# A change to a kernel

A Trainium2 kernel in Tile. Each change is traced through the code before it is run; then its result is given, and at the end why.

## The inputs

From the reference program:

~~~python
D_MODEL = 2048
BATCH = 1
SEQ = 512
DEPTH = 1
CHUNK = 64
N_BRANCH = 3
EPS = 1e-6
HG_DK = 128
HG_DV = 128
HG_WIDTH = D_MODEL // 2
HG_HEADS = HG_WIDTH // HG_DK
HG_VWIDTH = HG_HEADS * HG_DV
S5_WIDTH = D_MODEL // 2
S5_GROUP = 16
S5_GROUPS = S5_WIDTH // S5_GROUP
S5_STATE = 64
FOX_DH = 128
FOX_WIDTH = D_MODEL // 2
FOX_HEADS = FOX_WIDTH // FOX_DH
Q_BLOCK = 128
IN_SIZES = (HG_WIDTH, HG_WIDTH, HG_VWIDTH, HG_VWIDTH,
            S5_WIDTH, S5_WIDTH,
            FOX_WIDTH, FOX_WIDTH, FOX_WIDTH, FOX_HEADS, FOX_WIDTH,
            N_BRANCH * D_MODEL)
IN_WIDTH = sum(IN_SIZES)
kernel_name = 'hybrid_hgrn2_s5_fox_gated_merge'
_drawn_inputs = setup_inputs
def setup_inputs(seed: int = 0) -> dict:
    key = jax.random.key(seed)
    ks = jax.random.split(key, 24)
    f32 = jnp.float32
    nrm = lambda k, shape, s: jax.random.normal(k, shape, f32) * s
    n_idx = jnp.arange(S5_STATE, dtype=f32)
    return {
        'x': nrm(ks[0], (BATCH, SEQ, D_MODEL), 1.0),
        'norm_g': 1.0 + nrm(ks[1], (DEPTH, D_MODEL), 0.02),
        'w_in': nrm(ks[2], (DEPTH, D_MODEL, IN_WIDTH), D_MODEL ** -0.5),
        'b_gate': nrm(ks[3], (DEPTH, N_BRANCH * D_MODEL), 0.02),
        'fox_bf': jax.random.uniform(ks[4], (DEPTH, FOX_HEADS), f32, 1.0, 4.0),
        'hg_lb': nrm(ks[5], (DEPTH, HG_WIDTH), 0.1),
        'hg_norm_g': 1.0 + nrm(ks[6], (DEPTH, HG_VWIDTH), 0.02),
        's5_a_re': -0.5 + nrm(ks[7], (DEPTH, S5_GROUPS, S5_STATE), 0.01),
        's5_a_im': math.pi * n_idx + nrm(ks[8], (DEPTH, S5_GROUPS, S5_STATE), 0.01),
        's5_log_dt': jax.random.uniform(ks[9], (DEPTH, S5_GROUPS), f32, math.log(1e-3), math.log(1e-1)),
        's5_b_re': nrm(ks[10], (DEPTH, S5_GROUPS, S5_STATE, S5_GROUP), (2 * S5_GROUP) ** -0.5),
        's5_b_im': nrm(ks[11], (DEPTH, S5_GROUPS, S5_STATE, S5_GROUP), (2 * S5_GROUP) ** -0.5),
        's5_c_re': nrm(ks[12], (DEPTH, S5_GROUPS, S5_GROUP, S5_STATE), (2 * S5_STATE) ** -0.5),
        's5_c_im': nrm(ks[13], (DEPTH, S5_GROUPS, S5_GROUP, S5_STATE), (2 * S5_STATE) ** -0.5),
        's5_d': nrm(ks[14], (DEPTH, S5_WIDTH), 1.0),
        's5_w_glu': nrm(ks[15], (DEPTH, S5_WIDTH, 2 * S5_WIDTH), S5_WIDTH ** -0.5),
        'w_br_a': nrm(ks[16], (DEPTH, HG_VWIDTH, D_MODEL), HG_VWIDTH ** -0.5),
        'w_br_b': nrm(ks[17], (DEPTH, S5_WIDTH, D_MODEL), S5_WIDTH ** -0.5),
        'w_br_c': nrm(ks[18], (DEPTH, FOX_WIDTH, D_MODEL), FOX_WIDTH ** -0.5),
        'w_out': nrm(ks[19], (DEPTH, D_MODEL, D_MODEL), D_MODEL ** -0.5),
        'final_g': 1.0 + nrm(ks[20], (D_MODEL,), 0.02),
    }
def setup_inputs(seed=0):
    import zlib
    import numpy as np
    out = dict(_drawn_inputs(seed))
    spreads = {}
    factors = {'norm_g': 3.586,
     'b_gate': 8.0,
     'hg_norm_g': 24.294,
     's5_a_re': 64.0,
     's5_a_im': 64.0,
     's5_log_dt': 64.0,
     's5_b_re': 64.0,
     's5_b_im': 64.0,
     's5_c_re': 64.0,
     's5_c_im': 64.0,
     'final_g': 8.252}
    for name, (base, spread) in spreads.items():
        noise = np.random.default_rng([zlib.crc32(name.encode()), seed]).standard_normal(out[name].shape)
        drawn = base * np.exp(spread * noise) if base else spread * noise
        out[name] = __import__('jax').numpy.asarray(drawn.astype(out[name].dtype))
    for name, factor in factors.items():
        out[name] = (out[name] * factor).astype(out[name].dtype)
    return out
~~~

## The kernel

This version passes the check below. Parts that the changes do not touch are left out, as marked.

~~~python
import math
from contextlib import ExitStack
import concourse.bass as bass
import concourse.tile as tile
from concourse import mybir
from concourse._compat import with_exitstack
F32 = mybir.dt.float32
F32R = mybir.dt.float32r
BF16 = mybir.dt.bfloat16
I32 = mybir.dt.int32
U8 = mybir.dt.uint8
AF = mybir.ActivationFunctionType
ALU = mybir.AluOpType
MULT, ADD, SUB, MAX, MIN = ALU.mult, ALU.add, ALU.subtract, ALU.max, ALU.min
P = 128
T = 512
NT = T // P
D = 2048
KD = D // P
W = 1024
KW = W // P
H = 8
EPS = 1e-6
CHUNK = 64
NCH = T // CHUNK
LEVELS = (1, 2, 4, 8, 16, 32, 64)
NPAIR = 32
QP = 4
NQ = NPAIR // QP
L = 4
NC = T // L
AHEAD = 300
NEG = -1.0e30
MAGIC = 12582912.0
# ... lines 35 to 40 left out
PI_CLAMP = 3.1415925
GELU_S = math.sqrt(2.0 / math.pi)
@with_exitstack
def hybrid_kernel(ctx: ExitStack, tc: tile.TileContext, a: dict, out: bass.AP, dbg=None):
    nc = tc.nc
    V, S, G, TE = nc.vector, nc.scalar, nc.gpsimd, nc.tensor
    tt, ts, stt = V.tensor_tensor, V.tensor_scalar, V.scalar_tensor_tensor
    const = ctx.enter_context(tc.tile_pool(name="const", bufs=1))
    wp = ctx.enter_context(tc.tile_pool(name="wp", bufs=2))
    ps = ctx.enter_context(tc.tile_pool(name="ps", bufs=4, space=bass.MemoryType.PSUM))
    sm = ctx.enter_context(tc.tile_pool(name="sm", bufs=4, space=bass.MemoryType.PSUM))
    def acc(name):
        return ps.tile([P, 512], F32, tag="acc", name=name)
    def small(name):
        return sm.tile([P, 512], F32, tag="small", name=name)
    def load_const(key, shape, dt=F32, pool=const):
        t = pool.tile(shape, dt, name=key + "_t")
        nc.gpsimd.dma_start(t, a[key])
        return t
    def split(src, hi, lo):
        S.copy(hi, src)
        tt(lo, src, hi.bitcast(F32), SUB)
    def stream(key, g, k0, nk, n, dst=None):
        with tc.high_priority(offset=AHEAD):
            raw = wp.tile([P, nk, n], F32, tag="wraw", name="wraw", bufs=3)
            nc.sync.dma_start(raw, a[key][g][:, k0 * n:(k0 + nk) * n].rearrange("p (k n) -> p k n", k=nk))
            if dst is None:
                hi = wp.tile([P, nk, n], F32R, tag="whi", name="whi", bufs=2)
                lo = wp.tile([P, nk, n], F32R, tag="wlo", name="wlo", bufs=2)
            else:
                hi, lo = dst
            split(raw, hi, lo)
        return hi, lo
    def mm3(o, wh, wl, mh, ml, first, last, swap=False):
        if swap:
            wh, wl, mh, ml = mh, ml, wh, wl
        for i, (l_, r_) in enumerate(((wh, mh), (wh, ml), (wl, mh))):
            TE.matmul(o, l_, r_, start=first and i == 0, stop=last and i == 2)
    def proj_cm(key, g, nk_all, mh, ml, mk=acc, n=256):
        step = 1024 // n
        outs = [mk(f"{key}{g}_{c}") for c in range(n // P)]
        for k0 in range(0, nk_all, step):
            hi, lo = stream(key, g, k0, step, n)
            for c, o in enumerate(outs):
                cs = slice(c * P, (c + 1) * P)
                for k in range(step):
                    mm3(o, hi[:, k, cs], lo[:, k, cs], mh(k0 + k), ml(k0 + k),
                        k0 + k == 0, k0 + k == nk_all - 1)
        return outs
    def proj_tm(key, g, nk_all, sh, sl, n, mk=acc, step=4):
        outs = [mk(f"{key}{g}_{t}") for t in range(NT)]
        for k0 in range(0, nk_all, step):
            hi, lo = stream(key, g, k0, step, n)
            for t, o in enumerate(outs):
                for k in range(step):
                    mm3(o[:, :n], hi[:, k, :], lo[:, k, :], sh(k0 + k, t), sl(k0 + k, t),
                        k0 + k == 0, k0 + k == nk_all - 1, swap=True)
        return outs
    def rsqrt(pool, o, x, n):
        r = pool.tile([P, n], F32, tag="rsq_r", name="rsq_r")
        t = pool.tile([P, n], F32, tag="rsq_t", name="rsq_t")
        S.activation(r, x, AF.Ln)
        S.activation(r, r, AF.Exp, scale=-0.5)
        tt(t, r, r, MULT)
        tt(t, t, x, MULT)
        ts(t, t, -0.5, 1.5, MULT, ADD)
        tt(o, r, t, MULT)
    def cmul(o_r, o_i, a_r, a_i, b_r, b_i, t1, t2):
        tt(t1, a_r, b_r, MULT)
        tt(t2, a_i, b_i, MULT)
        tt(o_r, t1, t2, SUB)
        tt(t1, a_r, b_i, MULT)
        tt(t2, a_i, b_r, MULT)
        tt(o_i, t1, t2, ADD)
    def use_ln_exp():
        tc.keep_in_program_order(S.preload_act_table_set("natural_log_exp_and_others"))
    ident = const.tile([P, P], F32, name="ident")
    nc.scalar.dma_start(ident, a["c_ident"])
    use_ln_exp()
    hp = ctx.enter_context(tc.tile_pool(name="hp", bufs=1))
    hT_hi = hp.tile([P, KD, T], F32R, tag="h0", name="hT_hi")
    hT_lo = hp.tile([P, KD, T], F32R, tag="h1", name="hT_lo")
    with tc.tile_pool(name="xp", bufs=2) as xp:
        ng = xp.tile([P, D], F32, name="ng", bufs=1)
        nc.scalar.dma_start(ng, a["norm_g"].partition_broadcast(P))
        for t in range(NT):
            xt = xp.tile([P, D], F32, tag="xt", name="xt")
            nc.sync.dma_start(xt, a["x"][t * P:(t + 1) * P, :])
            sq = xp.tile([P, D], F32, tag="sq", name="sq", bufs=1)
            ss = xp.tile([P, 1], F32, tag="ss", name="ss")
            S.activation(sq, xt, AF.Square, accum_out=ss)
            ts(ss, ss, 1.0 / D, EPS, MULT, ADD)
            rs = xp.tile([P, 1], F32, tag="rs", name="rs")
            rsqrt(xp, rs, ss, 1)
            stt(xt, xt, rs, ng, MULT, MULT)
            for q in range(KD // 4):
                pt = small("pt")
                for i in range(4):
                    TE.transpose(pt[:, i * P:(i + 1) * P], xt[:, (4 * q + i) * P:(4 * q + i + 1) * P], ident)
                src = pt.rearrange("p (a b) -> p a b", a=4)
                split(src, hT_hi[:, 4 * q:4 * q + 4, t * P:(t + 1) * P],
                      hT_lo[:, 4 * q:4 * q + 4, t * P:(t + 1) * P])
    hT_hi_s = hT_hi.rearrange("p k (c s) -> p k c s", s=L)
    hT_lo_s = hT_lo.rearrange("p k (c s) -> p k c s", s=L)
    def hh(k):
        return hT_hi[:, k, :]
    def hl(k):
        return hT_lo[:, k, :]
    def hth(k, t):
        return hT_hi[:, k, t * P:(t + 1) * P]
    def htl(k, t):
        return hT_lo[:, k, t * P:(t + 1) * P]
    def s5_gen(sp, y_s):
        N = NPAIR
        def tl(nm, shape=None, **kw):
            return sp.tile(shape or [P, N], F32, name=nm, **kw)
        Z = [tl(f"Z{i}", [P, QP, L, 2, 16]) for i in range(2)]
        CA = [tl(f"CA{i}", [P, QP, L + 1, 2, 16]) for i in range(2)]
        TZ = tl("TZ", [P, QP, L, 32])
        EX = [tl(f"EX{i}", [P, QP, NC + 1]) for i in range(2)]
# ... lines 161 to 167 left out
        n_, r_, p_, t_ = tl("n_"), tl("r_"), tl("p_"), tl("t_")
        k_ = sp.tile([P, N], I32, name="k_")
# ... lines 170 to 184 left out
        dt_, mag, ang = tl("dt_"), tl("mag"), tl("ang")
        exp_exact(dt_, ld)
        tt(mag, ar, dt_, MULT)
        exp_exact(mag, mag)
        tt(ang, ai, dt_, MULT)
        ts(n_, ang, 1.0 / (2 * math.pi), MAGIC, MULT, ADD)
        ts(n_, n_, MAGIC, None, SUB)
        for c in (TWO_PI_1, TWO_PI_2, TWO_PI_3):
            stt(ang, n_, -c, ang, MULT, ADD)
        ts(ang, ang, -PI_CLAMP, PI_CLAMP, MAX, MIN)
        sn, cs = tl("sn"), tl("cs")
        S.activation(sn, ang, AF.Sin)
        stt(ang, ang, -1.0, ang, MULT, MIN)
        ts(ang, ang, math.pi / 2, None, ADD)
        S.activation(cs, ang, AF.Sin)
        pw_r, pw_i = tl("pw_r", [P, 5, N]), tl("pw_i", [P, 5, N])
        V.memset(pw_r[:, 0, :], 1.0)
        V.memset(pw_i[:, 0, :], 0.0)
# ... lines 203 to 208 left out
        r4 = tl("r4")
# ... lines 210 to 225 left out
        NU = 7
        u_r, u_i = tl("u_r", [P, NU, N]), tl("u_i", [P, NU, N])
        w_r, w_i, v_r, v_i = tl("w_r"), tl("w_i"), tl("v_r"), tl("v_i")
        def unit(o_r, o_i, x_r, x_i):
            tt(t1, x_r, x_r, MULT)
            tt(t2, x_i, x_i, MULT)
            tt(t1, t1, t2, ADD)
            ts(t1, t1, -0.5, 1.5, MULT, ADD)
            tt(o_r, x_r, t1, MULT)
            tt(o_i, x_i, t1, MULT)
        unit(v_r, v_i, cs, sn)
        cmul(w_r, w_i, v_r, v_i, v_r, v_i, t1, t2)
        unit(v_r, v_i, w_r, w_i)
        for m in range(NU):
            cmul(w_r, w_i, v_r, v_i, v_r, v_i, t1, t2)
            unit(u_r[:, m, :], u_i[:, m, :], w_r, w_i)
            v_r, v_i = u_r[:, m, :], u_i[:, m, :]
        yield
        utok = None
        for q in range(NQ):
            js = slice(q * QP, (q + 1) * QP)
            if q % 2 == 0:
                us = proj_tm("w_su", q // 2, KD, lambda k, t: hT_hi_s[:, k, :, t],
                             lambda k, t: hT_lo_s[:, k, :, t], 256)
                utok = tl("utok", [P, 2 * QP, L, 32])
                for t in range(L):
                    S.copy(utok[:, :, L - 1 - t, :], us[t][:, :256].rearrange("p (j c) -> p j c", c=32))
            bc_in = tl("bc_in", [P, 4, QP, 16], bufs=2)
            nc.gpsimd.dma_start(bc_in, a["s5_bc"][q].rearrange("p (i j c) -> p i j c", i=4, j=QP))
            bB_r, bB_i = tl("bB_r", [P, QP, 16]), tl("bB_i", [P, QP, 16])
            TA, TB = tl("TA", [P, QP, NC]), tl("TB", [P, QP, NC])
            ta, tb = (t_.rearrange("p j n -> p (j n)")[:, :QP * 80].rearrange("p (j s c) -> p j s c", j=QP, c=16)
                      for t_ in (TA, TB))
            bc = [P, QP, 16]
            cmul(bB_r, bB_i, zr[:, js].unsqueeze(2).to_broadcast(bc), zi[:, js].unsqueeze(2).to_broadcast(bc),
                 bc_in[:, 0], bc_in[:, 1], ta[:, :, 0, :], tb[:, :, 0, :])
            for kind, (dst, x_r, x_i) in enumerate(((Z, bB_r, bB_i), (CA, bc_in[:, 2], bc_in[:, 3]))):
# ... lines 263 to 278 left out
                for g2 in range(2):
                    hs = slice(g2 * 64, g2 * 64 + 64)
                    tt(dst[1][hs, :, :, g2, :], ta_[hs], tb_[hs], SUB if kind else ADD)
            VIN = [tl(f"VIN{i}", [P, QP, P]) for i in range(2)]
            for i in range(2):
                pt = small("s5pt")
                for j in range(QP):
                    TE.transpose(pt[:, j * P:(j + 1) * P],
                                 Z[i][:, j].rearrange("p s g c -> p (s g c)"), ident)
                S.copy(VIN[i], pt.rearrange("p (j n) -> p j n", j=QP))
            pk = small("s5pk")
            for j in range(QP):
                for i in range(2):
                    TE.matmul(pk[:32, j * P:(j + 1) * P], Z[i][:, j, 0].rearrange("p g c -> p (g c)"),
                              CA[i][:, j, 0:L].rearrange("p s g c -> p (s g c)"), start=i == 0, stop=i == 1)
            pkv = pk[:32].rearrange("p (j s c) -> p j s c", j=QP, s=L)
            dsk = tl("dsk", [32, QP, 32])
            tt(dsk, dcol[:, js].unsqueeze(2).to_broadcast([32, QP, 32]),
               ident[:32, :32].unsqueeze(1).to_broadcast([32, QP, 32]), MULT)
            tt(TZ[96:, :, 0, :], pkv[:, :, 0, :], dsk, ADD)
            V.tensor_copy(TZ[96:, :, 1:L, :], pkv[:, :, 1:L, :])
            for s in range(1, L):
                S.copy(TZ[32 * (L - 1 - s):32 * (L - s), :, s:L, :], TZ[96:, :, 0:L - s, :])
            PH = [tl(f"PH{i}", [P, QP, NC]) for i in range(2)]
            for i in range(2):
                G.memset(PH[i][:, :, 0:1], 1.0 - i)
            for m in range(NU):
                w = 1 << m
                sh = [P, QP, w]
                o = slice(w, 2 * w)
                ur = u_r[:, m, js].unsqueeze(2).to_broadcast(sh)
                ui = u_i[:, m, js].unsqueeze(2).to_broadcast(sh)
                cmul(PH[0][:, :, o], PH[1][:, :, o], PH[0][:, :, 0:w], PH[1][:, :, 0:w], ur, ui,
                     TA[:, :, 0:w], TB[:, :, 0:w])
            R4 = tl("R4", [P, QP, NC])
            G.memset(R4[:, :, 0:1], 0.0)
            V.tensor_copy(R4[:, :, 1:], r4[:, js].unsqueeze(2).to_broadcast([P, QP, NC - 1]))
            U = tl("U", [P, QP, NC])
            pu = small("s5pu")
            c0 = (q % 2) * QP
            for j in range(QP):
                TE.transpose(pu[:, j * P:(j + 1) * P], utok[:, c0 + j].rearrange("p s c -> p (s c)"), ident)
            S.copy(U, pu.rearrange("p (j n) -> p j n", j=QP))
            pv = [small("s5pv"), small("s5pv")]
            for i in range(2):
                for j in range(QP):
                    TE.matmul(pv[i][:, j * P:(j + 1) * P], VIN[i][:, j], U[:, j], start=True, stop=True)
            vr, vi = (p.rearrange("p (j n) -> p j n", j=QP) for p in pv)
            WV = [tl(f"WV{i}", [P, QP, NC]) for i in range(2)]
# ... lines 328 to 330 left out
            tt(TA, PH[0], vi, MULT)
            tt(TB, PH[1], vr, MULT)
            tt(WV[1], TA, TB, SUB)
            r4f = R4.rearrange("p j n -> p (j n)")
            for i in range(2):
                wf = WV[i].rearrange("p j n -> p (j n)")
                V.tensor_tensor_scan(wf, r4f, wf, 0.0, MULT, ADD)
            cmul(EX[0][:, :, 1:], EX[1][:, :, 1:], PH[0], PH[1], WV[0], WV[1], TA, TB)
            py = small("s5py")
            for j in range(QP):
                o = py.rearrange("p (t j c) -> p j t c", t=L, j=QP)[:, j]
                TE.matmul(o, U[:, j], TZ[:, j].rearrange("p s c -> p (s c)"), start=True, stop=False)
                for i in range(2):
                    TE.matmul(o, EX[i][:, j, 0:NC], CA[i][:, j, 1:].rearrange("p s g c -> p (s g c)"),
                              start=False, stop=i == 1)
            ga, gb = (t_.rearrange("p j n -> p (j n)") for t_ in (TA, TB))
            S.activation(ga, py, AF.Square)
            ts(ga, ga, 0.044715, 1.0, MULT, ADD)
            tt(ga, ga, py, MULT)
            S.activation(ga, ga, AF.Tanh, scale=GELU_S)
            stt(gb, ga, 1.0, py, ADD, MULT)
            pt = small("s5yt")
            for t in range(L):
                TE.transpose(pt[:, t * P:(t + 1) * P], gb[:, t * P:(t + 1) * P], ident)
            S.activation(y_s[:, q].rearrange("p (c t) -> p t c", t=L),
                         pt.rearrange("p (t c) -> p t c", t=L), AF.Copy, scale=0.5)
            yield
    def fox_gen(fp, c_s):
        tri = load_const("c_tri", [P, P], pool=fp)
        ones = fp.tile([P, P], F32, name="ones")
        V.memset(ones, 1.0)
        cmask = load_const("c_cmask", [P, P], pool=fp)
        cmask_bf = fp.tile([P, P], BF16, name="cmask_bf")
        ident_bf = fp.tile([P, P], BF16, name="ident_bf")
        V.tensor_copy(cmask_bf, cmask)
        V.tensor_copy(ident_bf, ident)
        bf = fp.tile([P, H], F32, name="bf")
        nc.gpsimd.dma_start(bf, a["fox_bf"].partition_broadcast(P))
        scale = float(P) ** -0.5
        for h in range(H):
            p, i = h // 2, h % 2
            if i == 0:
                v_ps = proj_tm("w_fv", p, KD, hth, htl, 258)
                v_s = fp.tile([P, NT, 256], F32, name="v_s")
                fx = fp.tile([P, NT, 2], F32, name="fx")
# ... lines 376 to 378 left out
                ls, z, z2, pl = (fp.tile([P, NT, 2], F32, name=n) for n in ("ls", "lz", "lz2", "lp"))
# ... lines 380 to 391 left out
                lsp = fp.tile([P, NT, 2], F32, name="lsp")
# ... lines 393 to 397 left out
                TE.matmul(pc[:, 0:8], tri, ls.rearrange("p t h -> p (t h)"), start=True, stop=False)
                TE.matmul(pc[:, 0:8], ones, lsp.rearrange("p t h -> p (t h)"), start=False, stop=True)
                ct = fp.tile([P, NT, 2], F32, name="ct")
                V.tensor_copy(ct, pc[:, 0:8].rearrange("p (t h) -> p t h", h=2))
                yield
            q_ps, = proj_cm("w_fq", h, KD, hh, hl, n=P)
            q_s = fp.tile([P, T], F32, name="q_s", bufs=2)
            S.activation(q_s, q_ps, AF.Copy, scale=scale)
            k_ps, = proj_cm("w_fk", h, KD, hh, hl, n=P)
            k_s = fp.tile([P, T], F32, name="k_s", bufs=2)
            S.copy(k_s, k_ps)
            g_ps, = proj_cm("w_fg", h, KD, hh, hl, n=P)
            gs = fp.tile([P, T], F32, name="gs", bufs=2)
            S.activation(gs, g_ps, AF.Tanh, scale=0.5)
            stt(gs, gs, 1.0, g_ps, ADD, MULT)
            dg = fp.tile([P, NT, P], F32, name="dg")
            tt(dg, ct[:, :, i:i + 1].to_broadcast([P, NT, P]), ident.unsqueeze(1).to_broadcast([P, NT, P]), MULT)
            pb = small("pb")
            TE.matmul(pb, ones, dg.rearrange("p t s -> p (t s)"), start=True, stop=True)
            pr = [fp.tile([P, (t + 1) * P], F32, name=f"pr{t}") for t in range(NT)]
            mx = fp.tile([P, NT], F32, name="mx")
            sums = fp.tile([P, NT], F32, name="sums")
# ... lines 420 to 422 left out
            for t in range(NT):
                n = (t + 1) * P
                sc = small("sc")
                TE.matmul(sc[:, :n], q_s[:, t * P:n], k_s[:, :n], start=True, stop=False)
                TE.matmul(sc[:, t * P:n], ident_bf, cmask_bf, start=False, stop=True)
                V.tensor_tensor_reduce(pr[t], sc[:, :n], pr[t], 1.0, -3.0e38, ADD, MAX,
                                       accum_out=mx[:, t:t + 1])
                ts(mx[:, t:t + 1], mx[:, t:t + 1], -1.0, None, MULT)
                S.activation(pr[t], pr[t], AF.Exp, bias=mx[:, t:t + 1], accum_out=sums[:, t:t + 1])
                V.reciprocal(sums[:, t:t + 1], sums[:, t:t + 1])
                ts(pr[t], pr[t], sums[:, t:t + 1], None, MULT)
            po = small("po")
            for j in range(NT):
                pt = small("pt2")
                for t in range(j, NT):
                    TE.transpose(pt[:, t * P:(t + 1) * P], pr[t][:, j * P:(j + 1) * P], ident)
                PT = fp.tile([P, T], F32, name="PT", bufs=2)
                S.copy(PT[:, j * P:], pt[:, j * P:])
                TE.matmul(po[:, j * P:], v_s[:, j, i * P:(i + 1) * P], PT[:, j * P:],
                          start=j == 0, stop=j == NT - 1)
            stt(c_s[:, h], po, 0.5, gs, MULT, MULT)
            yield
    def hgrn_gen(gp, a_s):
        reset = load_const("c_reset", [P, T], pool=gp)
        lm = gp.tile([P, len(LEVELS), P], U8, name="lm")
        for n0 in (0, 4):
            n = min(4, len(LEVELS) - n0)
            lmf = gp.tile([P, T], F32, tag="X", name="lmf", bufs=3)
# ... lines 451 to 454 left out
        lb, tmp, a_lb, l1m, dlm = (const.tile([P, H], F32, name=n) for n in ("lb", "lbt", "a_lb", "l1m", "dlm"))
# ... lines 456 to 464 left out
        tt(a_lb, a_lb, tmp, ADD)
        S.activation(l1m, lb, AF.Ln, scale=-1.0, bias=1.0)
        tt(dlm, l1m, a_lb, SUB)
        def t5(nm, **kw):
            return gp.tile([P, T], F32, tag=nm, name=nm, **kw)
        for h in range(H):
            p, i = h // 2, h % 2
            hc = slice(h, h + 1)
            z, = proj_cm("w_hf", h, KD, hh, hl, n=P)
            e, ls, k = t5("e"), t5("ls"), t5("k", bufs=2)
            S.activation(e, z, AF.Abs)
            S.activation(e, e, AF.Exp, scale=-1.0)
            S.activation(e, e, AF.Ln, bias=1.0)
            stt(ls, z, 0.0, e, MIN, SUB)
            tt(k, ls, z, SUB)
            S.activation(k, k, AF.Exp, bias=l1m[:, hc])
            S.activation(e, ls, AF.Abs, bias=dlm[:, hc])
            S.activation(e, e, AF.Exp, scale=-1.0)
            S.activation(e, e, AF.Ln, bias=1.0)
            ts(ls, ls, l1m[:, hc], a_lb[:, hc], ADD, MAX)
            tt(ls, ls, e, ADD)
            F = t5("F", bufs=2)
            V.tensor_tensor_scan(F, reset, ls, 0.0, MULT, ADD)
            q_ps, = proj_cm("w_hq", h, KD, hh, hl, n=P)
            q = t5("q", bufs=2)
            S.copy(q, q_ps)
            g_ps, = proj_cm("w_hg", h, KD, hh, hl, n=P)
            gs = t5("gs", bufs=2)
            S.activation(gs, g_ps, AF.Abs)
            S.activation(gs, gs, AF.Exp, scale=-1.0)
            S.activation(gs, gs, AF.Ln, bias=1.0)
            stt(gs, g_ps, 0.0, gs, MIN, SUB)
            S.activation(gs, gs, AF.Exp)
            tt(gs, gs, g_ps, MULT)
            if i == 0:
                v_ps = proj_tm("w_hi", p, KD, hth, htl, 256)
                v_s = gp.tile([P, NT, 256], F32, name="hv_s", bufs=2)
                for t in range(NT):
                    S.copy(v_s[:, t], v_ps[t][:, 0:256])
            ST = gp.tile([P, NT, P], F32, name="ST", bufs=2)
            pd = small("hpd")
            for t in range(NT):
                sl = slice(t * P, (t + 1) * P)
                TE.matmul(pd[:, sl], k[:, sl], q[:, sl], start=True, stop=True)
            tt(ST, pd.rearrange("p (t s) -> p t s", t=NT),
               ident.unsqueeze(1).to_broadcast([P, NT, P]), MULT)
            def level(n, X):
                pl = small("hpl")
                for t in range(NT):
                    sl = slice(t * P, (t + 1) * P)
                    TE.matmul(pl[:, sl], X[:, sl], X[:, sl], start=True, stop=True)
                V.copy_predicated(ST, lm[:, n, :].unsqueeze(1).to_broadcast([P, NT, P]),
                                  pl.rearrange("p (t s) -> p t s", t=NT))
            for n, b in enumerate(LEVELS[:-1]):
                nb = T // (2 * b)
                X, E = t5("X", bufs=3), t5("E", bufs=2)
                v = lambda t_: t_.rearrange("p (n h b) -> p n h b", h=2, b=b)
                Fv, Xv, Ev = v(F), v(X), v(E)
                mid = Fv[:, :, 0, b - 1:b].to_broadcast([P, nb, b])
                tt(Ev[:, :, 0], mid, Fv[:, :, 0], SUB)
                tt(Ev[:, :, 1], Fv[:, :, 1], mid, SUB)
                S.activation(E, E, AF.Exp)
                tt(Xv[:, :, 0], Ev[:, :, 0], v(k)[:, :, 0], MULT)
                tt(Xv[:, :, 1], Ev[:, :, 1], v(q)[:, :, 1], MULT)
                level(n, X)
            c3 = lambda t_: t_.rearrange("p (c s) -> p c s", s=CHUNK)
            F3 = c3(F)
            eL = gp.tile([P, NCH, 1], F32, name="eL")
            S.activation(eL, F3[:, :, CHUNK - 1:], AF.Exp)
            Kd, Qd, X = t5("X", bufs=3), t5("X", bufs=3), t5("E", bufs=2)
            tt(c3(Kd), F3[:, :, CHUNK - 1:].to_broadcast([P, NCH, CHUNK]), F3, SUB)
            S.activation(Kd, Kd, AF.Exp)
            S.activation(Qd, F, AF.Exp)
# ... lines 538 to 552 left out
            S1 = gp.tile([P, 2, P], F32, name="S1")
            S.copy(S1, po.rearrange("p (n h s) -> p n h s", h=2, s=P)[:, :, 0])
            ee = gp.tile([P, 2, 1], F32, name="ee")
            tt(ee[:, 0], eL[:, 2], eL[:, 3], MULT)
            tt(ee[:, 1], eL[:, 4], eL[:, 5], MULT)
            KQ = t5("X", bufs=3)
# ... lines 559 to 568 left out
            S2 = gp.tile([P, 2, 2, P], F32, name="S2")
            S.copy(S2, p2.rearrange("p (j i s) -> p j i s", j=2, i=2))
            def blk(s_, t):
                if t == s_:
                    return ST[:, t]
                if t == s_ + 1 and s_ != 1:
                    return S1[:, s_ // 2]
                return S2[:, s_, t - 2]
            pout = small("hpout")
            for t in range(NT):
                for s_ in range(t + 1):
                    TE.matmul(pout[:, t * P:(t + 1) * P], blk(s_, t), v_s[:, s_, i * P:(i + 1) * P],
                              start=s_ == 0, stop=s_ == t)
            sq, o_s = t5("E", bufs=2), t5("E", bufs=2)
            ss = gp.tile([P, NT], F32, name="oss")
            rs = gp.tile([P, NT], F32, name="ors")
            for t in range(NT):
                sl = slice(t * P, (t + 1) * P)
                S.activation(sq[:, sl], pout[:, sl], AF.Square, accum_out=ss[:, t:t + 1])
            ts(ss, ss, 1.0 / P, EPS, MULT, ADD)
            rsqrt(gp, rs, ss, NT)
            tt(o_s.rearrange("p (t s) -> p t s", t=NT), pout.rearrange("p (t s) -> p t s", t=NT),
               rs.unsqueeze(2).to_broadcast([P, NT, P]), MULT)
            pt = small("hpt")
            for t in range(NT):
                sl = slice(t * P, (t + 1) * P)
                TE.transpose(pt[:, sl], o_s[:, sl], ident)
            stt(a_s[:, h], pt, hng[:, hc], gs, MULT, MULT)
            yield
    L_, R_ = "left", "right"
    def pool(name, side):
        cm = tc.tile_pool(name=name, bufs=1, side=side)
        return cm.__enter__(), lambda: cm.__exit__(None, None, None)
    cy, end_cy = pool("cy", L_)
    c_s = cy.tile([P, KW, T], F32, tag="s0", name="c_s")
    y_s = cy.tile([P, KW, T], F32, tag="s1", name="y_s")
    fp, end_fp = pool("fox", L_)
    sp, end_sp = pool("s5", R_)
    s5, fox = s5_gen(sp, y_s), fox_gen(fp, c_s)
    for o in "vss" + "".join("s" + ("fv" if h % 2 else "f") for h in range(H - 1)):
        next(s5 if o == "s" else fox)
    end_sp()
    def dump(k, t):
        if dbg is not None:
            nc.sync.dma_start(dbg[k].rearrange("(k p) t -> p k t", p=P), t)
    def split_branch(pool, src):
        hi = pool.tile([P, KW, T], F32R, tag="br_hi", name="br_hi")
        lo = pool.tile([P, KW, T], F32R, tag="br_lo", name="br_lo")
        for k in range(KW):
            split(src[:, k], hi[:, k], lo[:, k])
        return lambda k: hi[:, k], lambda k: lo[:, k]
    def merge(br, b, key, bh, bl, first=False):
        for g in range(KD // 2):
            g_ps = proj_cm("w_mg" + key, g, KD, hh, hl)
            b_ps = proj_cm("w_br" + key, g, KW, bh, bl, mk=small)
            for c in range(2):
                d = 2 * g + c
                th = br.tile([P, T], F32, tag="th", name="th", bufs=2)
                S.activation(th, g_ps[c], AF.Tanh, scale=0.5, bias=bg[:, b, d:d + 1])
                stt(th, th, 1.0, b_ps[c], ADD, MULT)
                if first:
                    S.activation(mer[:, d], th, AF.Copy, scale=0.5)
                else:
                    stt(mer[:, d], th, 0.5, mer[:, d], MULT, ADD)
    bg = const.tile([P, 3, KD], F32, name="bg")
    nc.gpsimd.dma_start(bg, a["b_gate"])
    ts(bg, bg, 0.5, None, MULT)
    br, end_br = pool("br", R_)
    next(fox)
    dump("c", c_s)
    dump("y", y_s)
    yh, yl = split_branch(br, y_s)
    b_s = cy.tile([P, KW, T], F32, tag="s1", name="b_s")
    for g in range(KW // 2):
        sg = proj_cm("w_sg", g, KD, hh, hl)
        p2 = br.tile([P, 2, T], F32, name="p2")
        for c in range(2):
# ... lines 646 to 649 left out
        for c in range(2):
            th = br.tile([P, T], F32, tag="th", name="th", bufs=2)
# ... lines 652 to 657 left out
    mer = mp.tile([P, KD, T], F32, name="mer")
# ... lines 659 to 661 left out
    a_s = cy.tile([P, KW, T], F32, tag="s0", name="a_s")
    gp, end_gp = pool("hg", R_)
# ... lines 664 to 671 left out
    fg = op.tile([P, D], F32, name="fg")
    nc.gpsimd.dma_start(fg, a["final_g"].partition_broadcast(P))
    xo = [op.tile([P, D], F32, name=f"xo{t}") for t in range(NT)]
    for t in range(NT):
        nc.gpsimd.dma_start(xo[t], a["x"][t * P:(t + 1) * P, :])
    m_hi = hp.tile([P, KD, T], F32R, tag="h0", name="m_hi")
    m_lo = hp.tile([P, KD, T], F32R, tag="h1", name="m_lo")
# ... lines 679 to 685 left out
    NG = D // 512
    ss = [op.tile([P, NG], F32, name=f"ss{t}") for t in range(NT)]
    def finish(t, g, o_ps):
        sl = slice(g * 512, (g + 1) * 512)
        sq = op.tile([P, 512], F32, name="sq", bufs=2)
        tt(xo[t][:, sl], o_ps, xo[t][:, sl], ADD)
        S.activation(sq, xo[t][:, sl], AF.Square, accum_out=ss[t][:, g:g + 1])
# ... lines 693 to 697 left out
    wl_hi = wl.tile([P, KD, 512], F32R, name="wl_hi")
    wl_lo = wl.tile([P, KD, 512], F32R, name="wl_lo")
    for k in range(0, KD, 2):
        stream("w_out", NG - 1, k, 2, 512, dst=(wl_hi[:, k:k + 2], wl_lo[:, k:k + 2]))
    for t in range(NT):
# ... lines 703 to 706 left out
        s1 = op.tile([P, 1], F32, name="s1", bufs=2)
        rs = op.tile([P, 1], F32, name="rs", bufs=2)
# ... lines 709 to 718 left out
_COLS = {}
# ... lines 720 to 725 left out
def _layout(inp):
    import numpy as np
    def f(n):
        return np.asarray(inp[n])
    def blocks(w, n):
        k, m = w.shape
        return np.ascontiguousarray(w.reshape(k // P, P, m // n, n).transpose(2, 1, 0, 3).reshape(m // n, P, -1))
    w_in = f("w_in")[0]
    def cols(n):
        o, w = _COLS[n]
        return w_in[:, o:o + w]
    r = {}
    r["x"] = f("x")[0]
    r["norm_g"] = f("norm_g")[0]
    r["final_g"] = f("final_g")
    r["fox_bf"] = f("fox_bf")[0]
    r["b_gate"] = f("b_gate")[0].reshape(3, KD, P).transpose(2, 0, 1)
    r["hg_lb"] = f("hg_lb")[0].reshape(H, P).T
    r["hg_norm_g"] = f("hg_norm_g")[0].reshape(H, P).T
    for n in ("hi", "su", "sg", "mga", "mgb", "mgc"):
        r["w_" + n] = blocks(cols(n), 256)
    for n in ("hq", "hf", "hg", "fq", "fk", "fg"):
        r["w_" + n] = blocks(cols(n), P)
        fv, ff = cols("fv"), cols("ff")
# ... lines 750 to 756 left out
    r["w_out"] = blocks(f("w_out")[0], 512)
    def gp(v):
        return v.reshape(NPAIR, 2, 64).transpose(1, 2, 0).reshape(P, NPAIR)
    ld = np.broadcast_to(f("s5_log_dt")[0][:, None], (64, 64))
# ... lines 761 to 774 left out
def kernel(**inputs):
# ... lines 776 to 780 left out
    args = {k[3:]: nc.dram_tensor(k, v.shape, mybir.dt.from_np(v.dtype), kind="ExternalInput").ap()
            for k, v in arrays.items()}
    out = nc.dram_tensor("out_0", (T, D), F32, kind="ExternalOutput").ap()
# ... lines 784 to 788 left out
~~~

## The check

Each version is built for the chip and then run in the instruction-level simulator with its race detector on. The run must end, and the outputs must be finite and agree with the reference within bounds. A version can fail by a data race, a semaphore race, a deadlock, NaN or inf, wrong values, a read of memory that it has not written, or a refusal by the build. The simulator fills memory that was never written with NaN and refuses most reads of bytes that still belong to an earlier tile. Tile gives a tile its slot at its first write; tiles of one tag take their slots in the order in which the code first writes them, while other ready work may be reordered; a deadlock over slots is found when the kernel is built.

## Change 1, to the kernel above

~~~diff
--- before.py
+++ after.py
@@ -57,11 +57,12 @@
         t = pool.tile(shape, dt, name=key + "_t")
         nc.gpsimd.dma_start(t, a[key])
         return t
+    ahead = [0]
     def split(src, hi, lo):
         S.copy(hi, src)
         tt(lo, src, hi.bitcast(F32), SUB)
     def stream(key, g, k0, nk, n, dst=None):
-        with tc.high_priority(offset=AHEAD):
+        with tc.high_priority(offset=ahead[0]):
             raw = wp.tile([P, nk, n], F32, tag="wraw", name="wraw", bufs=3)
             nc.sync.dma_start(raw, a[key][g][:, k0 * n:(k0 + nk) * n].rearrange("p (k n) -> p k n", k=nk))
             if dst is None:
@@ -116,30 +117,44 @@
         tc.keep_in_program_order(S.preload_act_table_set("natural_log_exp_and_others"))
     ident = const.tile([P, P], F32, name="ident")
     nc.scalar.dma_start(ident, a["c_ident"])
+    ones = const.tile([P, P], F32, name="ones")
+    V.memset(ones, 1.0)
     use_ln_exp()
+    L_, R_ = "left", "right"
+    def pool(name, side):
+        cm = tc.tile_pool(name=name, bufs=1, side=side)
+        return cm.__enter__(), lambda: cm.__exit__(None, None, None)
     hp = ctx.enter_context(tc.tile_pool(name="hp", bufs=1))
     hT_hi = hp.tile([P, KD, T], F32R, tag="h0", name="hT_hi")
     hT_lo = hp.tile([P, KD, T], F32R, tag="h1", name="hT_lo")
-    with tc.tile_pool(name="xp", bufs=2) as xp:
-        ng = xp.tile([P, D], F32, name="ng", bufs=1)
-        nc.scalar.dma_start(ng, a["norm_g"].partition_broadcast(P))
+    xp, end_xp = pool("xp", R_)
+    ng = const.tile([P, KD], F32, name="ng")
+    rsB = xp.tile([P, T], F32, name="rsB")
+    xs = [xp.tile([P, D], F32, name=f"x{t}") for t in range(NT)]
+    for t in range(NT):
+        nc.sync.dma_start(xs[t], a["x"][t * P:(t + 1) * P, :])
+    nc.scalar.dma_start(ng, a["norm_g"])
+    pb = acc("rsb")
+    for t in range(NT):
+        sl = slice(t * P, (t + 1) * P)
+        sq = xp.tile([P, D], F32, name="sq")
+        ss = xp.tile([P, 1], F32, name="ss", bufs=2)
+        rs = xp.tile([P, 1], F32, name="rs", bufs=2)
+        S.activation(sq, xs[t], AF.Square, accum_out=ss)
+        ts(ss, ss, 1.0 / D, EPS, MULT, ADD)
+        rsqrt(xp, rs, ss, 1)
+        dg = xp.tile([P, P], F32, name="dg", bufs=2)
+        ts(dg, ident, rs, None, MULT)
+        TE.matmul(pb[:, sl], ones, dg, start=True, stop=True)
+        V.tensor_copy(rsB[:, sl], pb[:, sl])
+    for k in range(KD):
+        pt = small("pt")
         for t in range(NT):
-            xt = xp.tile([P, D], F32, tag="xt", name="xt")
-            nc.sync.dma_start(xt, a["x"][t * P:(t + 1) * P, :])
-            sq = xp.tile([P, D], F32, tag="sq", name="sq", bufs=1)
-            ss = xp.tile([P, 1], F32, tag="ss", name="ss")
-            S.activation(sq, xt, AF.Square, accum_out=ss)
-            ts(ss, ss, 1.0 / D, EPS, MULT, ADD)
-            rs = xp.tile([P, 1], F32, tag="rs", name="rs")
-            rsqrt(xp, rs, ss, 1)
-            stt(xt, xt, rs, ng, MULT, MULT)
-            for q in range(KD // 4):
-                pt = small("pt")
-                for i in range(4):
-                    TE.transpose(pt[:, i * P:(i + 1) * P], xt[:, (4 * q + i) * P:(4 * q + i + 1) * P], ident)
-                src = pt.rearrange("p (a b) -> p a b", a=4)
-                split(src, hT_hi[:, 4 * q:4 * q + 4, t * P:(t + 1) * P],
-                      hT_lo[:, 4 * q:4 * q + 4, t * P:(t + 1) * P])
+            TE.transpose(pt[:, t * P:(t + 1) * P], xs[t][:, k * P:(k + 1) * P], ident)
+        hk = xp.tile([P, T], F32, name="hk", bufs=3)
+        stt(hk, pt, ng[:, k:k + 1], rsB, MULT, MULT)
+        split(hk, hT_hi[:, k], hT_lo[:, k])
+    end_xp()
     hT_hi_s = hT_hi.rearrange("p k (c s) -> p k c s", s=L)
     hT_lo_s = hT_lo.rearrange("p k (c s) -> p k c s", s=L)
     def hh(k):
@@ -193,7 +208,7 @@
             stt(ang, n_, -c, ang, MULT, ADD)
         ts(ang, ang, -PI_CLAMP, PI_CLAMP, MAX, MIN)
         sn, cs = tl("sn"), tl("cs")
-        S.activation(sn, ang, AF.Sin)
+        tc.keep_in_program_order(S.activation(sn, ang, AF.Sin))
         stt(ang, ang, -1.0, ang, MULT, MIN)
         ts(ang, ang, math.pi / 2, None, ADD)
         S.activation(cs, ang, AF.Sin)
@@ -241,19 +256,25 @@
             unit(u_r[:, m, :], u_i[:, m, :], w_r, w_i)
             v_r, v_i = u_r[:, m, :], u_i[:, m, :]
         yield
-        utok = None
-        for q in range(NQ):
+        def su(q):
+            us = proj_tm("w_su", q // 2, KD, lambda k, t: hT_hi_s[:, k, :, t],
+                         lambda k, t: hT_lo_s[:, k, :, t], 256)
+            utok = tl("utok", [P, 2 * QP, L, 32])
+            for t in range(L):
+                S.copy(utok[:, :, L - 1 - t, :], us[t][:, :256].rearrange("p (j c) -> p j c", c=32))
+            return utok
+        def out_(q, ga):
+            pt = small("s5yt")
+            for t in range(L):
+                TE.transpose(pt[:, t * P:(t + 1) * P], ga[:, t * P:(t + 1) * P], ident)
+            S.activation(y_s[:, q].rearrange("p (c t) -> p t c", t=L),
+                         pt.rearrange("p (t c) -> p t c", t=L), AF.Copy, scale=0.5)
+        TA, TB = tl("TA", [P, QP, NC]), tl("TB", [P, QP, NC])
+        def tables(q):
             js = slice(q * QP, (q + 1) * QP)
-            if q % 2 == 0:
-                us = proj_tm("w_su", q // 2, KD, lambda k, t: hT_hi_s[:, k, :, t],
-                             lambda k, t: hT_lo_s[:, k, :, t], 256)
-                utok = tl("utok", [P, 2 * QP, L, 32])
-                for t in range(L):
-                    S.copy(utok[:, :, L - 1 - t, :], us[t][:, :256].rearrange("p (j c) -> p j c", c=32))
             bc_in = tl("bc_in", [P, 4, QP, 16], bufs=2)
             nc.gpsimd.dma_start(bc_in, a["s5_bc"][q].rearrange("p (i j c) -> p i j c", i=4, j=QP))
             bB_r, bB_i = tl("bB_r", [P, QP, 16]), tl("bB_i", [P, QP, 16])
-            TA, TB = tl("TA", [P, QP, NC]), tl("TB", [P, QP, NC])
             ta, tb = (t_.rearrange("p j n -> p (j n)")[:, :QP * 80].rearrange("p (j s c) -> p j s c", j=QP, c=16)
                       for t_ in (TA, TB))
             bc = [P, QP, 16]
@@ -279,6 +300,23 @@
                 for g2 in range(2):
                     hs = slice(g2 * 64, g2 * 64 + 64)
                     tt(dst[1][hs, :, :, g2, :], ta_[hs], tb_[hs], SUB if kind else ADD)
+            PH = [tl(f"PH{i}", [P, QP, NC]) for i in range(2)]
+            for i in range(2):
+                G.memset(PH[i][:, :, 0:1], 1.0 - i)
+            for m in range(NU):
+                w = 1 << m
+                sh = [P, QP, w]
+                o = slice(w, 2 * w)
+                ur = u_r[:, m, js].unsqueeze(2).to_broadcast(sh)
+                ui = u_i[:, m, js].unsqueeze(2).to_broadcast(sh)
+                cmul(PH[0][:, :, o], PH[1][:, :, o], PH[0][:, :, 0:w], PH[1][:, :, 0:w], ur, ui,
+                     TA[:, :, 0:w], TB[:, :, 0:w])
+            R4 = tl("R4", [P, QP, NC])
+            G.memset(R4[:, :, 0:1], 0.0)
+            V.tensor_copy(R4[:, :, 1:], r4[:, js].unsqueeze(2).to_broadcast([P, QP, NC - 1]))
+            return PH, R4
+        def matrices(q):
+            js = slice(q * QP, (q + 1) * QP)
             VIN = [tl(f"VIN{i}", [P, QP, P]) for i in range(2)]
             for i in range(2):
                 pt = small("s5pt")
@@ -299,20 +337,21 @@
             V.tensor_copy(TZ[96:, :, 1:L, :], pkv[:, :, 1:L, :])
             for s in range(1, L):
                 S.copy(TZ[32 * (L - 1 - s):32 * (L - s), :, s:L, :], TZ[96:, :, 0:L - s, :])
-            PH = [tl(f"PH{i}", [P, QP, NC]) for i in range(2)]
-            for i in range(2):
-                G.memset(PH[i][:, :, 0:1], 1.0 - i)
-            for m in range(NU):
-                w = 1 << m
-                sh = [P, QP, w]
-                o = slice(w, 2 * w)
-                ur = u_r[:, m, js].unsqueeze(2).to_broadcast(sh)
-                ui = u_i[:, m, js].unsqueeze(2).to_broadcast(sh)
-                cmul(PH[0][:, :, o], PH[1][:, :, o], PH[0][:, :, 0:w], PH[1][:, :, 0:w], ur, ui,
-                     TA[:, :, 0:w], TB[:, :, 0:w])
-            R4 = tl("R4", [P, QP, NC])
-            G.memset(R4[:, :, 0:1], 0.0)
-            V.tensor_copy(R4[:, :, 1:], r4[:, js].unsqueeze(2).to_broadcast([P, QP, NC - 1]))
+            return VIN
+        utok = None
+        for q in range(NQ + 1):
+            if q < NQ:
+                PH, R4 = tables(q)
+                yield
+                if q % 2 == 0:
+                    utok = su(q)
+                    yield
+            if q > 0:
+                out_(q - 1, ga)
+            if q == NQ:
+                return
+            VIN = matrices(q)
+            yield
             U = tl("U", [P, QP, NC])
             pu = small("s5pu")
             c0 = (q % 2) * QP
@@ -336,6 +375,7 @@
                 wf = WV[i].rearrange("p j n -> p (j n)")
                 V.tensor_tensor_scan(wf, r4f, wf, 0.0, MULT, ADD)
             cmul(EX[0][:, :, 1:], EX[1][:, :, 1:], PH[0], PH[1], WV[0], WV[1], TA, TB)
+            yield
             py = small("s5py")
             for j in range(QP):
                 o = py.rearrange("p (t j c) -> p j t c", t=L, j=QP)[:, j]
@@ -343,22 +383,15 @@
                 for i in range(2):
                     TE.matmul(o, EX[i][:, j, 0:NC], CA[i][:, j, 1:].rearrange("p s g c -> p (s g c)"),
                               start=False, stop=i == 1)
-            ga, gb = (t_.rearrange("p j n -> p (j n)") for t_ in (TA, TB))
+            ga = tl("ga", [P, QP * NC])
             S.activation(ga, py, AF.Square)
             ts(ga, ga, 0.044715, 1.0, MULT, ADD)
             tt(ga, ga, py, MULT)
             S.activation(ga, ga, AF.Tanh, scale=GELU_S)
-            stt(gb, ga, 1.0, py, ADD, MULT)
-            pt = small("s5yt")
-            for t in range(L):
-                TE.transpose(pt[:, t * P:(t + 1) * P], gb[:, t * P:(t + 1) * P], ident)
-            S.activation(y_s[:, q].rearrange("p (c t) -> p t c", t=L),
-                         pt.rearrange("p (t c) -> p t c", t=L), AF.Copy, scale=0.5)
+            stt(ga, ga, 1.0, py, ADD, MULT)
             yield
     def fox_gen(fp, c_s):
         tri = load_const("c_tri", [P, P], pool=fp)
-        ones = fp.tile([P, P], F32, name="ones")
-        V.memset(ones, 1.0)
         cmask = load_const("c_cmask", [P, P], pool=fp)
         cmask_bf = fp.tile([P, P], BF16, name="cmask_bf")
         ident_bf = fp.tile([P, P], BF16, name="ident_bf")
@@ -403,13 +436,11 @@
             q_ps, = proj_cm("w_fq", h, KD, hh, hl, n=P)
             q_s = fp.tile([P, T], F32, name="q_s", bufs=2)
             S.activation(q_s, q_ps, AF.Copy, scale=scale)
+            yield
             k_ps, = proj_cm("w_fk", h, KD, hh, hl, n=P)
             k_s = fp.tile([P, T], F32, name="k_s", bufs=2)
             S.copy(k_s, k_ps)
-            g_ps, = proj_cm("w_fg", h, KD, hh, hl, n=P)
-            gs = fp.tile([P, T], F32, name="gs", bufs=2)
-            S.activation(gs, g_ps, AF.Tanh, scale=0.5)
-            stt(gs, gs, 1.0, g_ps, ADD, MULT)
+            yield
             dg = fp.tile([P, NT, P], F32, name="dg")
             tt(dg, ct[:, :, i:i + 1].to_broadcast([P, NT, P]), ident.unsqueeze(1).to_broadcast([P, NT, P]), MULT)
             pb = small("pb")
@@ -431,6 +462,12 @@
                 S.activation(pr[t], pr[t], AF.Exp, bias=mx[:, t:t + 1], accum_out=sums[:, t:t + 1])
                 V.reciprocal(sums[:, t:t + 1], sums[:, t:t + 1])
                 ts(pr[t], pr[t], sums[:, t:t + 1], None, MULT)
+            yield
+            g_ps, = proj_cm("w_fg", h, KD, hh, hl, n=P)
+            gs = fp.tile([P, T], F32, name="gs")
+            S.activation(gs, g_ps, AF.Tanh, scale=0.5)
+            stt(gs, gs, 1.0, g_ps, ADD, MULT)
+            yield
             po = small("po")
             for j in range(NT):
                 pt = small("pt2")
@@ -467,8 +504,7 @@
         tt(dlm, l1m, a_lb, SUB)
         def t5(nm, **kw):
             return gp.tile([P, T], F32, tag=nm, name=nm, **kw)
-        for h in range(H):
-            p, i = h // 2, h % 2
+        def decays(h):
             hc = slice(h, h + 1)
             z, = proj_cm("w_hf", h, KD, hh, hl, n=P)
             e, ls, k = t5("e"), t5("ls"), t5("k", bufs=2)
@@ -485,9 +521,13 @@
             tt(ls, ls, e, ADD)
             F = t5("F", bufs=2)
             V.tensor_tensor_scan(F, reset, ls, 0.0, MULT, ADD)
+            return k, F
+        def queries(h):
             q_ps, = proj_cm("w_hq", h, KD, hh, hl, n=P)
             q = t5("q", bufs=2)
             S.copy(q, q_ps)
+            return q
+        def gates(h):
             g_ps, = proj_cm("w_hg", h, KD, hh, hl, n=P)
             gs = t5("gs", bufs=2)
             S.activation(gs, g_ps, AF.Abs)
@@ -496,11 +536,21 @@
             stt(gs, g_ps, 0.0, gs, MIN, SUB)
             S.activation(gs, gs, AF.Exp)
             tt(gs, gs, g_ps, MULT)
-            if i == 0:
-                v_ps = proj_tm("w_hi", p, KD, hth, htl, 256)
-                v_s = gp.tile([P, NT, 256], F32, name="hv_s", bufs=2)
-                for t in range(NT):
-                    S.copy(v_s[:, t], v_ps[t][:, 0:256])
+            return gs
+        def values(p):
+            v_ps = proj_tm("w_hi", p, KD, hth, htl, 256)
+            v_s = gp.tile([P, NT, 256], F32, name="hv_s", bufs=2)
+            for t in range(NT):
+                S.copy(v_s[:, t], v_ps[t][:, 0:256])
+            return v_s
+        nxt = decays(0), queries(0), gates(0), values(0)
+        for h in range(H):
+            i = h % 2
+            hc = slice(h, h + 1)
+            (k, F), q, gs, v_s = nxt
+            more = h + 1 < H
+            if more:
+                kF = decays(h + 1)
             ST = gp.tile([P, NT, P], F32, name="ST", bufs=2)
             pd = small("hpd")
             for t in range(NT):
@@ -527,6 +577,10 @@
                 tt(Xv[:, :, 0], Ev[:, :, 0], v(k)[:, :, 0], MULT)
                 tt(Xv[:, :, 1], Ev[:, :, 1], v(q)[:, :, 1], MULT)
                 level(n, X)
+                if n == 2 and more:
+                    q_ = queries(h + 1)
+            if more:
+                g_ = gates(h + 1)
             c3 = lambda t_: t_.rearrange("p (c s) -> p c s", s=CHUNK)
             F3 = c3(F)
             eL = gp.tile([P, NCH, 1], F32, name="eL")
@@ -579,6 +633,8 @@
                 for s_ in range(t + 1):
                     TE.matmul(pout[:, t * P:(t + 1) * P], blk(s_, t), v_s[:, s_, i * P:(i + 1) * P],
                               start=s_ == 0, stop=s_ == t)
+            if more:
+                nxt = kF, q_, g_, (v_s if i == 0 else values(h // 2 + 1))
             sq, o_s = t5("E", bufs=2), t5("E", bufs=2)
             ss = gp.tile([P, NT], F32, name="oss")
             rs = gp.tile([P, NT], F32, name="ors")
@@ -595,18 +651,18 @@
                 TE.transpose(pt[:, sl], o_s[:, sl], ident)
             stt(a_s[:, h], pt, hng[:, hc], gs, MULT, MULT)
             yield
-    L_, R_ = "left", "right"
-    def pool(name, side):
-        cm = tc.tile_pool(name=name, bufs=1, side=side)
-        return cm.__enter__(), lambda: cm.__exit__(None, None, None)
     cy, end_cy = pool("cy", L_)
     c_s = cy.tile([P, KW, T], F32, tag="s0", name="c_s")
     y_s = cy.tile([P, KW, T], F32, tag="s1", name="y_s")
     fp, end_fp = pool("fox", L_)
     sp, end_sp = pool("s5", R_)
     s5, fox = s5_gen(sp, y_s), fox_gen(fp, c_s)
-    for o in "vss" + "".join("s" + ("fv" if h % 2 else "f") for h in range(H - 1)):
-        next(s5 if o == "s" else fox)
+    ahead[0] = AHEAD
+    steps = "fsss"
+    for h in range(H):
+        steps += "fsfffsf" + ("" if h == H - 1 else "sfs" if h % 2 else "s") + "s"
+    for o in steps:
+        next(s5 if o == "s" else fox, None)
     end_sp()
     def dump(k, t):
         if dbg is not None:
@@ -634,7 +690,6 @@
     nc.gpsimd.dma_start(bg, a["b_gate"])
     ts(bg, bg, 0.5, None, MULT)
     br, end_br = pool("br", R_)
-    next(fox)
     dump("c", c_s)
     dump("y", y_s)
     yh, yl = split_branch(br, y_s)
@@ -736,7 +791,7 @@
         return w_in[:, o:o + w]
     r = {}
     r["x"] = f("x")[0]
-    r["norm_g"] = f("norm_g")[0]
+    r["norm_g"] = f("norm_g")[0].reshape(KD, P).T
     r["final_g"] = f("final_g")
     r["fox_bf"] = f("fox_bf")[0]
     r["b_gate"] = f("b_gate")[0].reshape(3, KD, P).transpose(2, 0, 1)
~~~

### Trace

1. Hunks in order.
- `stream` takes its priority from `ahead[0]`, 0 until it is set to `AHEAD` before the driver loop.
- `ones` moves to `const`. `pool` moves up. The norm prologue is rewritten: pool `xp` on the right side, `ng` as [P, KD], `rsB`, four `x{t}` tiles, one `acc` bank `rsb`, and `hk` with 3 slots.
- The first `Sin` is kept in program order.
- `s5_gen` is split into `su`, `out_`, `tables` and `matrices`. It gains yields and a ninth trip, q = NQ. `TA`/`TB` are made once, and `ga` is new (tag `ga`, one slot).
- `fox_gen` gains yields after q, k, scores and gate. `gs` goes to one slot and its projection moves later.
- `hgrn_gen` prefetches head h+1 through `decays`, `queries`, `gates` and `values`.
- The driver string is new, with `next(..., None)`. The later `next(fox)` is removed.
- `norm_g` is laid out as `reshape(KD, P).T`.

2. Norm prologue: do the scales land on the right elements?
- `dg` is `ident` scaled by row with `rs`. `ones.T @ dg` puts rs[s] in column s on all partitions, so `rsB[:, sl]` holds the token scales for t = 0..3 in disjoint 128-column ranges.
- Each matmul has `start=True`, and nothing accumulates across ranges, so clearing the bank's written-bits loses no data.
- For k = 0, 7, 15, `pt[:, t*P:(t+1)*P]` holds features k*128+p of token block t. `ng[p, k]` is norm_g[k*128+p], which the new layout gives. All four quarters of `pt` are written before `stt` reads it.
- The operands of `stt` are one PSUM tensor, one SBUF tensor and a [P,1] scalar, which is legal: the Trainium skill's PSUM page allows at most one PSUM tensor input for VectorE.
- `split(hk, hT_hi[:, k], hT_lo[:, k])` covers all 16 k.

3. Space for `xp`: x 32 KiB, sq 8, rsB 2, hk 6, dg 1, plus a few small tiles, about 49 KiB. On the left are wp (28), hp (64) and a small const. The sum is far below 208 KiB. In the S5/fox phase `ga` adds 2 KiB, the single `gs` slot gives 2 KiB back, and `ones` moves from one pool to another. Growth is only the small `ng`.

4. S5 data across the new cuts: can `tables(q+1)` overwrite something still needed?
- `PH`, `R4` and `CA` for q are last read by the final `cmul` and by the `py` matmuls, both before `tables(q+1)` in code order.
- `TA`/`TB` are scratch. Since `ga` is now its own tile, `tables(q+1)` does not destroy the activation waiting for `out_(q, ga)`.
- `utok` from `su(2)` is written in trip q = 2, after the `pu` transposes of q = 1. `out_(1, ga)` comes before the next `tl("ga")` write. The accesses are ordered by tile history, so this closes.

5. Fox count. Each head yields after q, k, scores, gate and `c_s`, five times, and even heads yield once more after `ct`. The total is 8*5 + 4 = 44. The string has one f in `"fsss"`, five in each `"fsfffsf"`, and one in `"sfs"` for h = 1, 3, 5: 1 + 40 + 3 = 44. The 44th `next` runs head 7 through `stt(c_s[:, 7], ...)`, so the removed `next(fox)` is covered.

6. S5 count: how many `next` calls does `out_(7, ga)` need?
- Setup yields once. The old driver confirms this: `"vss"` plus seven s gave 9 calls, for one setup yield and eight quads, so no hidden yield sits in the setup.
- Even q now yields after `tables`, `su`, `matrices`, the scan/`cmul` part and the `ga` part: 5. Odd q yields 4 times. Over q = 0..7 that is 4*5 + 4*4 = 36, and with setup 37.
- `out_(7, ga)` runs in trip q = 8, after the 37th yield, so it needs call 38.

7. s letters in the string. `"fsss"` has 3. Each head has 2 in `"fsfffsf"` and 1 in the trailing `"s"`. The middle part adds 1 for h = 0, 2, 4, 6, adds 2 for h = 1, 3, 5, and adds 0 for h = 7. The per-head counts are 4, 5, 4, 5, 4, 5, 4, 3 = 34. The total is 37, one short.

8. Check by hand, since one miscount would change the finding.
- `"fsss"`: setup, tables(0), su(0).
- h = 0: matrices(0), scan 0, ga 0, tables(1).
- h = 1: out_(0) with matrices(1), scan 1, ga 1, tables(2), su(2).
- h = 2: out_(1) with matrices(2), scan 2, ga 2, tables(3). The pattern repeats up to h = 6, which ends at tables(7).
- h = 7: out_(6) with matrices(7), scan 7, and with the final `"s"` ga 7. It stops at the yield after `stt(ga, ga, 1.0, py, ADD, MULT)`.
- Then `end_sp()` runs. No later printed line resumes `s5`, and the diff adds no call. The `None` default only hides a finished generator; it supplies no missing step.

9. Who else writes `y_s[:, 7]`? `y_s` is [P, 8, T]. Its only printed writer is the activation in `out_`, reached for q = 0..6. The old body wrote slice 7 before its last yield; the new one defers it to trip 8. With `ga` of q = 7 unread, the build has no reason visible here to add anything.

10. Who reads it? `split_branch(br, y_s)` loops over k in range(KW), and at k = 7 does `S.copy(hi, src)` on `y_s[:, 7]`, then `tt(lo, src, ...)`. Those 2 KiB per partition lie on the left above const, wp and hp, at about 95 to 127 KiB. `xp` now sits on the right, from about 159 KiB up, so its tiles did not touch them. They are bytes that nothing wrote, filled with NaN.

11. Remaining place: HGRN prefetch. `k`, `F`, `q`, `gs` and `hv_s` have two slots each, for head h and h+1. `e` and `ls` are finished inside `decays`. For odd h, `values(h // 2 + 1)` makes pairs 1, 2, 3. At h = 7 `more` is false, so nothing reads an unset `kF`. No cycle over slots appears.

12. Weighing. The prologue, the fox cuts and the HGRN prefetch close. The S5 driver is one call short on every schedule, so `y_s[:, 7]` is read by `S.copy` without ever being written. The forecast is a failure at that read of unwritten memory. A report as NaN is the near alternative, because it is the same bytes.

Verdict before the run: it reads memory that it has not written, or goes out of bounds (chance of passing: 3 in 100).

### Result

The version read memory that it had not written, or went out of bounds.

~~~text
RuntimeError: Attempt to read data for sbuf tensor y_s_309 (id: 57) accessed memory that's uninitialized
~~~

## Trying a fix

Steps 6 to 10 found this fault: `y_s_309` (id 57) is the `y_s` whose slice 7 `out_(7, ga)` never writes, the string having 37 s letters for 38 calls. The repair can supply the missing s after `ga` 7, before `end_sp()`; the string owns that schedule.

~~~diff
--- before.py
+++ after.py
@@ -661,5 +661,5 @@
     steps = "fsss"
     for h in range(H):
-        steps += "fsfffsf" + ("" if h == H - 1 else "sfs" if h % 2 else "s") + "s"
+        steps += "fsfffsf" + ("sfs" if h % 2 and h < H - 1 else "s") + "s"
     for o in steps:
         next(s5 if o == "s" else fox, None)
~~~

Head 7 now ends in two s letters: the first produces `ga` for q = 7, the second enters trip 8, runs `out_(7, ga)` and returns, which the `None` default absorbs. The count is 38, the f count stays 44, and no tile is added. What remains is the risk of a wrong value or a race that the early stop hid in the merge or the HGRN prefetch; those traced clean, so a pass is likely. Chance of passing: 88 in 100.

The patched version passed the check.

The pass confirms the count: the 38th call writes `y_s[:, 7]` before `end_sp()`. It was not run on a chip. The patch cures the fault and gives up no part of the change. Two phrases of the forecast are false. "no tile is added": `out_(7, ga)` takes one more `small("s5yt")` tile from the existing PSUM slots. "those traced clean": the trace examined the HGRN prefetch, not the merge.

## Why change 1 failed

A generator runs only as far as its `next` calls take it; the rule comes from the code. A write placed after the last yield needs one call more than there are yields.

In the earlier passing kernel the activation into `y_s[:, q]` stood before each quad's last yield, so the calls that reached every yield also made every write.

A chip would be harmed too: by the code, one eighth of the S5 branch is never written to `y_s`, and stale bytes would stand in its place (not run).

The trace in hindsight. The forecast was right. Steps 6 to 8 decided it: 38 calls needed, 37 made; both recount correctly, as does fox's 44.

Step 4 is false in "`PH`, `R4` and `CA` for q are last read by the final `cmul` and by the `py` matmuls": `R4` is last read through `r4f` by `V.tensor_tensor_scan`. The order still holds.

Step 10 is loose in "Those 2 KiB per partition lie ... at about 95 to 127 KiB": by the tile shapes that 32 KiB span holds both `c_s` and `y_s`, and slice 7 is only 2 KiB of it.

Step 11 is false for `hv_s` in "two slots each, for head h and h+1": one `hv_s` tile serves both heads of a pair, so its two slots hold two pairs.

The base of that span and the path into the GLU rest on left-out lines. The result settles step 12's doubt between an unwritten read and NaN. The patched version's pass shows, for build and simulator, that the space and the HGRN slots suffice.

To carry over. When a change adds yields to a generator driven by a hand-written step string, or moves an output write past its last yield, count the calls needed to reach that final write against the letters in the string. A `next` with default `None` hides surplus calls and supplies no missing one.
